# A change to a kernel

A Trainium2 kernel in raw Bass. Each change is traced through the code before it is run; then its result is given, and at the end why.

## The inputs

From the reference program:

~~~python
D_MODEL = 1024
BATCH = 1
SEQ = 512
DEPTH = 1
D_PLE = 256
RWKV_WIDTH = D_MODEL // 2
RWKV_HEAD = 64
RWKV_HEADS = RWKV_WIDTH // RWKV_HEAD
DECAY_LORA = 64
AAA_LORA = 64
GATE_LORA = 128
GN_EPS = RWKV_HEAD * 1e-5
DIFF_WIDTH = D_MODEL // 2
DIFF_HEADS = 4
DIFF_HEAD_DIM = DIFF_WIDTH // DIFF_HEADS // 2
SUBLN_EPS = 1e-5
Q_BLOCK = 128
D_FF = 4 * D_MODEL
NORM_EPS = 1e-6
RWKV_COLS = 3 * RWKV_WIDTH + DECAY_LORA + AAA_LORA + GATE_LORA
ATTN_COLS = 3 * DIFF_WIDTH
GATE_COLS = 2 * D_MODEL
IN_COLS = RWKV_COLS + ATTN_COLS + GATE_COLS
PLE_DIM = 256
EPS = 1e-6
GLA_HEADS = 4
GLA_DK = D_MODEL // 2 // GLA_HEADS
GLA_DV = D_MODEL // GLA_HEADS
GLA_RANK = 16
GLA_TAU = 16.0
GLA_CHUNK = 64
GLA_QK_W = GLA_HEADS * GLA_DK
GLA_V_W = GLA_HEADS * GLA_DV
ATT_GROUPS = ((128, 1), (512, 4), (2048, 16))
ATT_HEADS_PER_GROUP = 4
ATT_HEAD_DIM = 128
N_ATT_GROUPS = len(ATT_GROUPS)
N_ATT_HEADS = N_ATT_GROUPS * ATT_HEADS_PER_GROUP
ATT_W = ATT_HEADS_PER_GROUP * ATT_HEAD_DIM
def setup_inputs(seed=0):
    out = dict(first_inputs(seed))
    for name, value in second_inputs(seed + 1).items():
        if name != "x":
            out[name + "_2"] = value
    return out
def setup_inputs(seed=0):
    import zlib
    import numpy as np
    out = dict(_drawn_inputs(seed))
    spreads = {}
    factors = {'rwkv_w2': 8.0,
     'rwkv_a0': 3.804,
     'rwkv_a2': 4.272,
     'rwkv_k_k': 6.357,
     'rwkv_k_a': 3.326,
     'rwkv_lnx_w': 3.485,
     'rwkv_lnx_b': 8.0,
     'lam_k1': 2.745,
     'lam_k2': 4.305,
     'norm_ple_g': 7.851,
     'ln1_2': 4.016,
     'b_a_2': 3.345,
     'gla_gn_2': 22.068,
     'ln2_2': 12.078,
     'ln3_2': 200.0,
     'ln_f_2': 22.675,
     'p_2': 8.0,
     'w_pp_2': 8.0,
     'w_pg_2': 8.0,
     'rel_bias_2': 6.071}
    for name, (base, spread) in spreads.items():
        noise = np.random.default_rng([zlib.crc32(name.encode()), seed]).standard_normal(out[name].shape)
        drawn = base * np.exp(spread * noise) if base else spread * noise
        out[name] = jnp.asarray(drawn.astype(out[name].dtype))
    for name, factor in factors.items():
        out[name] = (out[name] * factor).astype(out[name].dtype)
    return out
~~~

## The kernel

This version passes the check below. Parts that the changes do not touch are left out, as marked.

~~~python
from contextlib import ExitStack
import numpy as np
import concourse.bass as bass
from concourse import mybir
F32 = mybir.dt.float32
F32R = mybir.dt.float32r
ALU = mybir.AluOpType
ACT = mybir.ActivationFunctionType
AX = mybir.AxisListType
T = 512
NEG = -1.0e30
RATIO = 0.4
VECS = [("g_mix", 8), ("mu", 14), ("w0", 4), ("a0", 4), ("k_k", 4), ("k_a", 4), ("r_k", 4),
        ("lnx_w", 4), ("lnx_b", 4), ("subln", 1), ("g_mlp", 8), ("g_ple", 8), ("g_fin", 8),
        ("ln1", 8), ("b_a", 4), ("gn", 8), ("ln2", 8), ("ln3", 8), ("ln_f", 8)]
VOFF = {}
_o = 0
for _n, _k in VECS:
    VOFF[_n] = (_o, _k)
    _o += _k
NVEC = _o
CONSTS = [("ident", 128), ("ones", 128), ("bones", 128), ("i64", 64), ("maskg", 128),
          ("m1t", 64), ("lvl", 384), ("mgla", 64), ("cmask", 512), ("alibi", 512), ("mblk", 128)]
COFF = {}
# ... lines 25 to 28 left out
NCONST = _o
class Sem:
    def __init__(self, handle):
        self.h = handle
        self.n = 0
class Op:
    def __init__(self, f, ns):
        self.f, self.ns = f, ns
class Lane:
    def __init__(self):
        self.items = []
        self.seen = {}
        self.t = 0.0
    def wait(self, *marks):
        for mark in marks:
            if mark is None:
                continue
            sem, n, t = mark
            self.t = max(self.t, t)
            if self.seen.get(id(sem), 0) < n:
                self.seen[id(sem)] = n
                self.items.append((None, sem, n))
    def do(self, op, sem=None, by=1, late=0.0):
        self.t += op.ns
        if sem is None:
            self.items.append((op.f, None, 0))
            return None
        sem.n += by
        self.items.append((op.f, sem, by))
        return (sem, sem.n, self.t + late)
    def play(self, eng):
        for f, sem, n in self.items:
            if f is None:
                eng.wait_ge(sem.h, n)
            elif sem is None:
                f(eng)
            else:
                f(eng).then_inc(sem.h, n)
class Banks:
    def __init__(self, n):
        self.free = {i: () for i in range(n)}
    def spare(self):
        return sum(ms is not None for ms in self.free.values())
    def take(self):
        at = {b: max([m[2] for m in ms] or [0.0]) for b, ms in self.free.items() if ms is not None}
        b = min(at, key=at.get)
        marks = self.free[b]
        self.free[b] = None
        return b, marks
    def release(self, b, *marks):
        self.free[b] = marks
def build_kernel(nc, A):
    ctx = ExitStack()
    with ctx:
        def sb(name, cols, dt=F32, rows=128):
            return ctx.enter_context(nc.sbuf_tensor(name, [rows, cols], dt))
        def sem(name):
            return Sem(ctx.enter_context(nc.semaphore(name)))
        s_pe, s_act, s_dve, s_pool = sem("s_pe"), sem("s_act"), sem("s_dve"), sem("s_pool")
        NRAW, NSPL = 4, 3
        W_AT = (0, 2, 7)
        s_raw = [sem(f"s_raw{i}") for i in range(NRAW)]
        s_io = {}
        PE, AC, DV, PO, SP = Lane(), Lane(), Lane(), Lane(), Lane()
        def pe(fs, *w):
            PE.wait(*w)
            for f in fs[:-1]:
                PE.do(f)
            return PE.do(fs[-1], s_pe, late=60.0)
        def act(f, *w):
            AC.wait(*w)
            return AC.do(f, s_act, late=200.0)
        def dve(f, *w):
            DV.wait(*w)
            return DV.do(f, s_dve, late=120.0)
        def pool(f, *w):
            PO.wait(*w)
            return PO.do(Op(f.f, 2 * f.ns), s_pool, late=120.0)
        def dma(dst, src, name, *w):
            if name not in s_io:
                s_io[name] = sem(name)
            SP.wait(*w)
            return SP.do(Op(lambda e: e.dma_start(dst, src), 1000.0), s_io[name], 16, late=2500.0)
        def free_size(a):
            n = 1
            for d in a.shape[1:]:
                n *= d
            return n
        def mm(out, lhsT, rhs, start=True, stop=True):
            n = free_size(rhs)
            if rhs.dtype == F32:
                n *= 4 if lhsT.shape[0] > 64 else 2
            return Op(lambda e: e.matmul(out, lhsT, rhs, start=start, stop=stop), max(80.0, 3 + n / 2.4))
        def tr(out, in_, ident):
            return Op(lambda e: e.transpose(out, in_, ident), 4 * 128 / 2.4)
        def fn(out, in_, func, **kw):
            extra = 135 * sum(kw.get(k) is not None and not isinstance(kw[k], float) for k in ("scale", "bias"))
            return Op(lambda e: e.activation(out, in_, func, **kw),
                      55 + 0.83 * free_size(out) + extra + 90 * ("accum_out" in kw))
        def dv(f, out, per, extra=70):
            return Op(f, extra + per * free_size(out))
        def tt(out, a, b, op):
            return dv(lambda e: e.tensor_tensor(out, a, b, op), out, 1.04)
        def ts(out, a, s1, op0, s2=None, op1=None):
            if op1 is None:
                return dv(lambda e: e.tensor_scalar(out, a, s1, None, op0=op0), out, 0.6, 120)
            return dv(lambda e: e.tensor_scalar(out, a, s1, s2, op0=op0, op1=op1), out, 0.6, 120)
        def cp(out, a):
            return dv(lambda e: e.tensor_copy(out, a), out, 0.6)
        def zero(out, v=0.0):
            return dv(lambda e: e.memset(out, v), out, 0.6)
        def rcp(out, a):
            return dv(lambda e: e.reciprocal(out, a), out, 6.2)
        def scan(out, mask, a):
            return dv(lambda e: e.tensor_tensor_scan(out, mask, a, 0.0, op0=ALU.mult, op1=ALU.add), out, 2.1)
        def ttr(out, a, b, scale, init, op0, op1, accum):
            return dv(lambda e: e.tensor_tensor_reduce(out=out, in0=a, in1=b, scale=scale, scalar=init, op0=op0,
                                                       op1=op1, accum_out=accum), out, 1.04, 100)
        def stt(out, a, s, b, op0, op1):
            return dv(lambda e: e.scalar_tensor_tensor(out=out, in0=a, scalar=s, in1=b, op0=op0, op1=op1), out,
                      1.04, 130)
        def table(name):
            return Op(lambda e: e.preload_act_table_set(name), 1300.0)
        def v3(a, n):
            return a.rearrange("p (a b) -> p a b", a=n)
        P = ctx.enter_context(nc.psum_tensor("P", [128, 8 * 512], F32))
        def bank(i, n=1):
            return P[:, 512 * i:512 * (i + n)]
        CST = sb("CST", NCONST)
        VEC = sb("VEC", NVEC)
        DVC = sb("DVC", 40)
        SML = sb("SML", 416)
        RAW = [sb(f"RAW{i}", 1024) for i in range(NRAW)]
        WHI = [sb(f"WHI{i}", 1024, F32R) for i in range(NSPL)]
        WLO = [sb(f"WLO{i}", 1024, F32R) for i in range(NSPL)]
        HH = sb("HH", 8 * T, F32R)
        HL = sb("HL", 8 * T, F32R)
        RS = sb("RS", T)[:, :]
        EYE = sb("EYE", 4, F32R, 4)
        NB = 61
        with nc.sbuf_tensor("AREN", [128, NB * 512], F32) as AREN:
            pass
        with ExitStack() as again:
            ARR = [again.enter_context(nc.sbuf_tensor(f"ARR{b}", [128, 512], F32R)) for b in range(NB)]
        def ar(b, n=1):
            assert b + n <= NB
            return AREN[:, 512 * b:512 * (b + n)]
        def cst(name):
            o, k = COFF[name]
            return CST[:, o:o + k]
        def vec(name, i=None):
            o, k = VOFF[name]
            if i is None:
                return VEC[:, o:o + k]
            return VEC[:, o + i:o + i + 1]
        ident = cst("ident")
        RCOLS = [12, 13] + [4 * w + 2 * jj + j for jj in range(2) for w in range(3) for j in range(2)]
# ... lines 186 to 204 left out
        def w_dma():
            n = wst["dma"]
            if n < len(w_order):
                wst["dma"] += 1
                name, i = w_order[n]
                s = n % NRAW
                if n >= NRAW:
                    SP.wait(w_lo[n - NRAW])
                w_raw[n] = SP.do(Op(lambda e: e.dma_start(RAW[s][:, :], A[name][i]), 2000.0), s_raw[s], 16, late=2500.0)
        def w_split():
            n = wst["split"]
            wst["split"] += 1
            s, h = n % NRAW, n % NSPL
            free = w_free.get(n - NSPL)
            w_hi[n] = act(fn(WHI[h][:, :], RAW[s][:, :], ACT.Copy), w_raw[n], free)
            def lower():
                yield (w_hi[n],)
                w_lo[n] = dve(tt(WLO[h][:, :], RAW[s][:, :], WHI[h][:, :].bitcast(F32), ALU.subtract), w_hi[n], free)
                w_dma()
            start(lower())
        def w_next():
            n = wst["use"]
            wst["use"] += 1
            while wst["split"] < min(n + NSPL, len(w_order)):
                k = wst["split"] - NSPL
                if (k >= 0 and k not in w_free) or wst["split"] not in w_raw:
                    break
                w_split()
            yield from until(lambda: n in w_lo)
            h = n % NSPL
            return n, WHI[h], WLO[h], (w_hi[n], w_lo[n])
        banks = Banks(8)
        live = []
        def spawn(*streams):
            live.extend([0.0, s_] for s_ in streams)
        def step(c):
            marks = next(c[1], StopIteration)
            if marks is StopIteration:
                live.remove(c)
            elif marks is None:
                return False
            else:
                c[0] = max([0.0] + [m[2] for m in marks if m is not None])
            return True
        pace = {"lead": 0.0, "ratio": 0.0}
        LEAD = 1500.0
# ... lines 251 to 265 left out
        def start(stream):
            c = [0.0, stream]
            live.append(c)
            step(c)
        def until(ready):
            while not ready():
                yield None
        def reuse(marks, k):
            if k < 0:
                return None
            yield from until(lambda: k in marks)
            return marks[k]
        ALL = slice(0, T)
        def row(out, wh, wl, wi, x, first, last, mark=False, cs=ALL):
            wsl = slice(128 * wi, 128 * (wi + 1))
            PE.wait(*x[2])
            PE.do(mm(out, wh[:, wsl], x[0][:, cs], start=first, stop=False))
            PE.do(mm(out, wh[:, wsl], x[1][:, cs], start=False, stop=False))
            f = mm(out, wl[:, wsl], x[0][:, cs], start=False, stop=last)
            return PE.do(f, s_pe, late=60.0) if last or mark else PE.do(f)
        def unit(w, blocks, evac, mark=None, cs=ALL):
# ... lines 287 to 322 left out
        def group(ops, *w):
            yield w
            yield from until(lambda: banks.spare() > 0)
            b, free = banks.take()
            d = pe(ops(bank(b)), *free, *w)
            return b, bank(b), d
        def rstd(out, src, scale, eps, done, *w):
            a = act(fn(out, src, ACT.Ln, scale=scale, bias=eps), done, *w)
            return act(fn(out, out, ACT.Exp, scale=-0.5), a), a
        class Cols:
            def __init__(self, a, b):
                self.at, self.end = 512 * a, 512 * b
            def __call__(self, n):
                v = AREN[:, self.at:self.at + n]
                self.at += n
                assert self.at <= self.end
                return v
# ... lines 340 to 350 left out
        EPS6, EPS5, EPSG = DVC[:, 38:39], DVC[:, 37:38], DVC[:, 36:37]
        m_eps = [pool(zero(a, v)) for a, v in ((EPS6, 1e-6), (EPS5, 1e-5), (EPSG, 64e-5))]
        omu = DVC[:, 6:20]
        m_omu = pool(ts(omu, vec("mu"), -1.0, ALU.mult, 1.0, ALU.add), m_v)
        subg = DVC[:, 20:21]
        m_subg = pool(ts(subg, vec("subln"), 0.8, ALU.mult), m_v)
        gl = DVC[:, 28:36]
        m_gl = pool(tt(gl, vec("g_fin"), vec("ln1"), ALU.mult), m_v)
        class Norm:
            def __init__(self, acc, *tmps, tail=0):
                self.acc, self.tmps, self.n, self.m, self.use = acc, tmps, 0, None, {}
                self.first, self.last, self.rs = 8 - tail, [], None
            def add(self, xs, *w, g=None, cs=ALL):
# ... lines 364 to 371 left out
                if n < self.first:
                    self.m = self.use[n] = pool(tt(self.acc, self.acc, t, ALU.add), sq, self.m)
                else:
                    self.last.append((t, sq, cs))
                return sq
            def total(self, cs=ALL):
                yield from until(lambda: self.n >= 8 and (self.first == 8 or any(l[2] == cs for l in self.last)))
                parts = [(self.acc, self.m)] + [l[0:2] for l in self.last if l[2] == cs]
                yield (m_c, *[m for _, m in parts])
                yield from until(lambda: banks.spare() > 0)
                b, free = banks.take()
                out = bank(b)[:, 0:cs.stop - cs.start]
                for i, (t, m) in enumerate(parts):
                    d = pe([mm(out, cst("ones"), t[:, cs], start=i == 0, stop=i == len(parts) - 1)], m_c, m, *free)
                return b, out, d
            def end(self, out, *w, cs=ALL):
                b, src, d = yield from self.total(cs)
                self.rs, rd = rstd(out, src, 1.0 / 1024, EPS6, d, *w)
                banks.release(b, rd)
        hblk = lambda j: (HH[:, T * j:T * (j + 1)], HL[:, T * j:T * (j + 1)])
        def arr(b):
            return ARR[b][:, :]
        def split(H, xs, g, *w):
            h = act(fn(H[0], xs, ACT.Copy, **({} if g is None else {"scale": g})), *w)
            yield (h,)
            if g is None:
                l = dve(tt(H[1], xs, H[0].bitcast(F32), ALU.subtract), h, *w)
            else:
                l = dve(stt(H[1], xs, g, H[0].bitcast(F32), ALU.mult, ALU.subtract), h, *w)
            return h, l
        HX = {}
        nrm1 = Norm(ar(8), ar(9), ar(10), ar(11))
        def at_once(gen):
            while True:
                try:
                    next(gen)
                except StopIteration as e:
                    return e.value
        for j in range(8):
            HX[j] = (*hblk(j), at_once(split(hblk(j), ar(j), vec("g_mix", j), m_x[j], m_v)))
            if j in W_AT:
                w_split()
                at_once(live.pop()[1])
        AC.wait(*m_eps)
        for j in range(8):
            nrm1.add(ar(j), m_x[j])
        m_eye = pool(cp(EYE[:, :], ident[0:4, 0:4]), m_c)
        u_at, at_free = {}, {}
        def ev_attn(i, b, out, done):
            h, w = divmod(i, 3)
            yield from until(lambda: nrm1.rs)
            free = yield from reuse(at_free, h - 2)
            yield nrm1.rs, free
            u_at[h, w] = dve(tt(ar(14 + 3 * (h % 2) + w), out, RS, ALU.mult), done, nrm1.rs, free)
            banks.release(b, u_at[h, w])
            yield (u_at[h, w],)
        def diff_attention():
            t0 = dve(ttr(SML[:, 256:320], SML[:, 0:64], SML[:, 64:128], 1.0, 0.0, ALU.mult, ALU.add, DVC[:, 2:3]),
                     m_lam)
            t1 = dve(ttr(SML[:, 320:384], SML[:, 128:192], SML[:, 192:256], 1.0, 0.0, ALU.mult, ALU.add,
                         DVC[:, 3:4]), m_lam)
            t2 = act(fn(DVC[:, 4:6], DVC[:, 2:4], ACT.Exp), t0, t1)
            nlam = DVC[:, 1:2]
            t3 = dve(tt(nlam, DVC[:, 5:6], DVC[:, 4:5], ALU.subtract), t2)
            m_nlam = dve(ts(nlam, nlam, -0.2, ALU.add), t3)
            OFF = [0, 128, 384, 768]
            KOF = [0, 512, 896, 1152]
            S = [AREN[:, 512 * 25 + 1280 * c:512 * 25 + 1280 * (c + 1)] for c in range(2)]
            PT = AREN[:, 512 * 22:512 * 22 + 1280]
            BIA, SQ, RO = ar(30), ar(31), ar(32)
            pt_free = tp_free = sq_free = vt_free = m_ttr = m_exp = None
            for h in range(4):
                q, k, v = (ar(14 + 3 * (h % 2) + w) for w in range(3))
                VT = ar(20 + h % 2)
                yield from until(lambda: (h, 2) in u_at)
                b, o, d = yield from group(lambda o: [tr(o[:, 128 * kb:128 * kb + 128], v[:, 128 * kb:128 * kb + 128],
                                                         ident) for kb in range(4)], m_c, u_at[h, 2])
                m_vt = act(fn(VT, o, ACT.Copy), d, vt_free)
                banks.release(b, m_vt)
                bia = dve(ts(BIA, cst("alibi"), 8.0 * 2.0 ** (-2.0 * (h + 1)), ALU.mult), m_c, m_ttr)
                ex = {}
                for c in range(2):
                    rows = slice(64 * c, 64 * c + 64)
                    for qb in range(4):
                        n = 128 * (qb + 1)
                        b, o, d = yield from group(
                            lambda o: [mm(o[:, 0:n], q[rows, 128 * qb:128 * qb + 128], k[rows, 0:n])],
                            u_at[h, 0], u_at[h, 1])
                        sl = S[c][:, OFF[qb]:OFF[qb] + n]
                        m_ttr = dve(ttr(sl, o[:, 0:n], BIA[:, 512 - n:512], 0.125, -3.0e38, ALU.add, ALU.max,
                                        SML[:, 384 + 4 * c + qb:385 + 4 * c + qb]), d, bia, tp_free, m_exp)
                        banks.release(b, m_ttr)
                    nm = dve(ts(SML[:, 392 + 4 * c:396 + 4 * c], SML[:, 384 + 4 * c:388 + 4 * c], -1.0, ALU.mult),
                             m_ttr)
                    for qb in range(4):
                        n = 128 * (qb + 1)
                        sl = S[c][:, OFF[qb]:OFF[qb] + n]
                        col = 4 * c + qb
                        ex[c, qb] = act(fn(sl, sl, ACT.Exp, bias=SML[:, 392 + col:393 + col],
                                           accum_out=SML[:, 400 + col:401 + col]), nm)
                at_free[h] = d
                m_exp = ex[1, 3]
                yield (m_exp,)
                r = dve(rcp(SML[:, 408:416], SML[:, 400:408]), ex[1, 3])
                r = dve(ts(SML[:, 412:416], SML[:, 412:416], nlam, ALU.mult), r, m_nlam)
                aw = []
                for qb in range(4):
                    n = 128 * (qb + 1)
                    s0, s1 = (S[c][:, OFF[qb]:OFF[qb] + n] for c in range(2))
                    m = dve(ts(s0, s0, SML[:, 408 + qb:409 + qb], ALU.mult), r)
                    aw.append(dve(stt(s0, s1, SML[:, 412 + qb:413 + qb], s0, ALU.mult, ALU.add), m))
                pts = []
                for kb in range(3, -1, -1):
                    b, o, tp_free = yield from group(
                        lambda o: [tr(o[:, 128 * (qb - kb):128 * (qb - kb + 1)],
                                      S[0][:, OFF[qb] + 128 * kb:OFF[qb] + 128 * kb + 128], ident)
                                   for qb in range(kb, 4)], *aw)
                    n = 512 - 128 * kb
                    pts.append(act(fn(PT[:, KOF[kb]:KOF[kb] + n], o[:, 0:n], ACT.Copy), tp_free, pt_free))
                    banks.release(b, pts[-1])
                b, o, d = yield from group(
                    lambda o: [mm(o[:, 128 * kb:512], VT[:, 128 * kb:128 * kb + 128],
                                  PT[:, KOF[kb]:KOF[kb] + 512 - 128 * kb], start=kb == 0, stop=kb == 3)
                               for kb in range(4)], *pts, m_vt)
                pt_free = vt_free = d
                m_o = act(fn(ar(57 + h), o, ACT.Copy), d)
                sq = act(fn(SQ, o, ACT.Square), d, sq_free)
                banks.release(b, sq)
                b, o, sq_free = yield from group(lambda o: [mm(o, cst("ones"), SQ)], sq)
                m, rd = rstd(RO, o, 1.0 / 128, EPS5, sq_free, m_ob.get(h - 1))
                banks.release(b, rd)
                m_ob[h] = dve(tt(ar(57 + h), ar(57 + h), RO, ALU.mult), m, m_o)
        cc, ufree, gst = {}, {}, {}
        m_ob = {}
        area = Cols(14, 57)
        Rf, Kf, Vf = (v3(ar(4 * i, 4), 4) for i in range(3))
        WA, GD = ar(12), ar(13)
        SW, EP, AA = area(2048), area(2080), area(2048)
        EPv = v3(EP, 32)
        EPj = EP.rearrange("p (j c b) -> p j c b", j=4, c=8)
        SWj, AAj = v3(SW, 4), v3(AA, 4)
        sizes = dict(kk=256, tmp=256, kp=256, ba=256, bon=256, BK=512, BH=512, AR=512, G=1024, T=256, Q=256, X=256,
                     AX=512, W=256, VU=512, BT=512, QT=256)
        bufs = [{n: area(k) for n, k in sizes.items()} for _ in range(2)]
        STs = [[area(128) for _ in range(4)] for _ in range(2)]
        usl = [area(513) for _ in range(2)]
        G2 = cst("alibi")
        CD = float(np.exp(-0.5))
        m_uz = [pool(zero(u[:, 0:1])) for u in usl]
        def ev_rwkv(i, b, out, done):
            j = RCOLS[i]
            u = usl[i % 2]
            free = yield from reuse(ufree, i - 2)
            m = dve(tt(u[:, 1:513], out, RS, ALU.mult), done, free)
            v = act(fn(ar(j), u[:, 1:513], ACT.Copy, scale=omu[:, j:j + 1]), m, m_omu)
            banks.release(b, m)
            yield m, v
            ufree[i] = cc[j] = dve(stt(ar(j), u[:, 0:512], vec("mu", j), ar(j), ALU.mult, ALU.add), v, m_uz[i % 2])
        def ev_gate(j, b, out, done):
            g = usl[j % 2][:, 1:513]
            yield from until(lambda: 13 in ufree)
            free = yield from reuse(gst, j - 2)
            m = dve(tt(g, out, RS, ALU.mult), done, free, ufree[13])
            banks.release(b, m)
            yield (m,)
            gst[j] = dma(A["gates"][j], g, f"d_g{j % 2}", m)
# ... lines 538 to 540 left out
        def rwkv_all():
# ... lines 542 to 548 left out
            glob["sg"] = act(fn(GD, GD, ACT.Sigmoid), cc[13])
            glob["one"] = pool(zero(EPv[:, :, 0:1], 1.0), *ob)
            glob["s0"] = [pool(zero(s[0]), *ob) for s in STs]
            for j in range(4):
                b, o, d = yield from group(lambda o: [mm(o, w2[0:64, j, :], WA[0:64, :])], th, m_w2)
# ... lines 554 to 561 left out
            for j in range(4):
                ep[j] = act(fn(EPj[:, j, :, 1:65], v3(SWj[:, j, :], 8), ACT.Exp, scale=-CD), sc[j])
                em[j] = act(fn(SWj[:, j, :], SWj[:, j, :], ACT.Exp, scale=CD), ep[j])
        rws = [slice(0, 64), slice(64, 128)]
        c64 = lambda v: v.rearrange("p j (c t) -> p j c t", c=2)
        jp = [(j, p) for j in range(2) for p in range(2)]
        units = [(j, p, h) for j in range(2) for h in range(2) for p in range(2)]
        class Pair:
            def __init__(self, jj):
                self.jj = jj
                self.B = B = bufs[jj]
                self.js = slice(2 * jj, 2 * jj + 2)
                self.v2 = {n: v3(B[n], 2) for n in ("kk", "tmp", "kp", "ba", "bon", "W")}
                self.BK = B["BK"].rearrange("p (j s t) -> p j s t", j=2, s=4)
                self.BH = B["BH"].rearrange("p (j s t) -> p j s t", j=2, s=4)
                self.AR = B["AR"].rearrange("p (j x c t) -> p j x c t", j=2, x=2, c=2)
                self.rel = {(n, -1): None for n in ("BK", "BH", "AR", "tmp")}
                self.front_done = {}
            def col(self, n):
                return vec(n)[:, self.js].unsqueeze(2).to_broadcast([128, 2, 128])
            def front(self):
# ... lines 583 to 590 left out
                for q in range(4):
                    tk = slice(128 * q, 128 * q + 128)
                    Rq, Kq, Aq = Rf[:, js, tk], Kf[:, js, tk], AAj[:, js, tk]
                    epq = EPj[:, js, 2 * q:2 * q + 2, :]
# ... lines 595 to 610 left out
                    fr = [self.rel[n, q - 1] for n in ("BK", "BH", "AR")]
                    m_r = pool(tt(self.AR[:, :, 1, :, :], c64(Rq), epq[:, :, :, 1:65], ALU.mult), *rm, *ep.values(),
                               *fr)
                    m_kk = dve(tt(B["kk"], B["kk"], B["tmp"], ALU.mult), m2)
# ... lines 615 to 618 left out
                    m_b = dve(tt(self.BK[:, :, 0:4:3, :], c64(v2["ba"]), emq, ALU.mult), m_ba)
                    bh = [pool(tt(BHf[:, :, 128 * p:128 * p + 128], BKf[:, :, 128 * p:128 * p + 128],
                                  epq[:, :, p, 64:65].to_broadcast([128, 2, 128]), ALU.mult), m_b, m_k)
                          for p in range(2)]
                    m4 = pool(tt(v2["tmp"], Rq, v2["kp"], ALU.mult), m_kk, m_kp, *rm)
                    m4 = pool(tt(v2["tmp"], v2["tmp"], col("r_k"), ALU.mult), m4)
                    ba_free, kk_free, kp_free = m_b, m_a, m4
                    self.front_done[q] = (m_a, m_r, m_b, m_k, bh, m4)
                    yield (m_b,)
            def core(self):
                jj, B, js, v2, col = self.jj, self.B, self.js, self.v2, self.col
                BK, BH, AR = self.BK, self.BH, self.AR
                Gv = B["G"].rearrange("p (h j c x t) -> p h j c x t", h=2, j=2, c=2, x=2)
                VU = B["VU"].rearrange("p (j c n) -> p j c n", j=2, c=2)
                BT = B["BT"].rearrange("p (j c n) -> p j c n", j=2, c=2)
                AX = v3(B["AX"], 4)
# ... lines 635 to 639 left out
                kj = lambda a, j, p, h: v3(a, 4)[rws[h], 2 * j + p, :]
                Gu = lambda rows, j, p, h, x: Gv[rows, h, j, p, x, :]
                ST = STs[jj]
                i64b = cst("i64").unsqueeze(1).to_broadcast([128, 4, 64])
# ... lines 644 to 650 left out
                for q in range(4):
                    tk = slice(128 * q, 128 * q + 128)
                    Rq, Vq = Rf[:, js, tk], Vf[:, js, tk]
                    epq = EPj[:, js, 2 * q:2 * q + 2, :]
# ... lines 655 to 661 left out
                    for h in range(2):
# ... lines 663 to 667 left out
                        banks.release(b, gm[-1])
                    mt, mq = [], []
                    for h in range(2):
                        b, o, d = yield from group(
# ... lines 672 to 675 left out
                        for p in range(2):
                            mq.append(pool(tt(Qm_h[rws[p], :, h, :], Gv[rws[p], h, :, p, 0, :],
                                              cst("m1t")[rws[p]].unsqueeze(1).to_broadcast([64, 2, 64]),
                                              ALU.mult), gm[h], fr["Q"], (s_pool, s_pool.n, 0.0)))
                    self.rel["BK", q] = d
                    m_T = dve(tt(v3(Tm, 4), v3(Tm, 4), i64b, ALU.add), *mt)
                    m_Q = pool(tt(v3(Qm, 4), v3(Qm, 4), i64b, ALU.add), *mq)
                    b, o, d = yield from group(
                        lambda o: [tr(v3(o, 4)[:, j, :], AR[:, j, 0, :, :], ident) for j in range(2)]
                        + [mm(v3(o, 4)[rws[1 - p], 2 + j, :], Vq[:, j, 64 * p:64 * p + 64], ident) for j, p in jp],
                        m_a, *vm)
                    m_AX = act(fn(AX[:, :, 0:64], v3(o[:, 0:256], 4), ACT.Copy), d, fr["AX"])
                    mvt = [act(fn(VU[rws[1 - p], :, p, :], v3(o, 4)[rws[1 - p], 2:4, :], ACT.Copy), d, fr["VU"])
                           for p in range(2)]
                    banks.release(b, mvt[-1])
# ... lines 691 to 693 left out
                    self.rel["BH", q] = d
                    m_bt = act(fn(B["BT"], o, ACT.Copy), d, fr["BT"])
                    banks.release(b, m_bt)
                    b, o, d = yield from group(
                        lambda o: [mm(th(o[:, 0:256], j, p, h), Gu(rws[1 - p], j, p, h, 0),
                                      VU[rws[1 - p], j, p, 64 * h:64 * h + 64]) for j, p, h in units], *mvt, *gm)
                    m_X1 = act(fn(AX[:, :, 64:128], v3(o[:, 0:256], 4), ACT.Copy), d)
                    banks.release(b, m_X1)
                    b, o, d = yield from group(lambda o: [mm(o[:, 0:256], cst("bones"), B["tmp"])], m4)
                    self.rel["tmp", q] = d
                    m_bon = dve(tt(v2["bon"], v3(o[:, 0:256], 2), Vq, ALU.mult), d, *vm, fr["bon"])
                    banks.release(b, m_bon)
                    m_bon = pool(tt(v2["bon"], v2["bon"], col("lnx_b"), ALU.add), m_bon)
                    for lev in range(1, 6):
                        b, o, d = yield from group(
# ... lines 709 to 724 left out
                        banks.release(b, m_Q)
                    m_dg = [pool(tt(TmD[:, :, p, :], cst("i64").unsqueeze(1).to_broadcast([128, 2, 64]),
                                    epq[:, :, p, 64:65].to_broadcast([128, 2, 64]), ALU.mult), fr["T"])
                            for p in range(2)]
# ... lines 729 to 732 left out
                    o4 = v3(o, 4)
                    m_W = act(fn(v3(B["W"], 4), o4[:, :, 0:64], ACT.Copy), d, fr["W"])
                    m_U = [act(fn(VU[rws[p], :, p, :].rearrange("p j (h t) -> p j h t", h=2),
                                  o4[rws[p], :, 64:128].rearrange("p (j h) t -> p j h t", j=2), ACT.Copy), d, fr["VU"])
                           for p in range(2)]
                    banks.release(b, m_U[-1])
# ... lines 739 to 756 left out
                    fr["BT"] = d
                    m_N = act(fn(Xm, o[:, 0:256], ACT.Copy), d, fr["X"])
                    banks.release(b, m_N)
                    for p in range(2):
# ... lines 761 to 773 left out
                    def outputs(o):
                        o = v3(o[:, 0:256], 2)
                        fs = []
                        for j, p, h in units:
                            oo = o[rws[h], j, 64 * p:64 * p + 64]
                            fs.append(mm(oo, v3(ST[(2 * q + p) % 4], 2)[rws[h], j, :], kj(QT, j, p, h), stop=False))
                            fs.append(mm(oo, VU[:, j, p, 64 * h:64 * h + 64], Gu(slice(0, 128), j, p, h, 1),
                                         start=False))
                        return fs
                    b, o, d = yield from group(outputs, *m_QT, *m_U, st[min(2 * q + 1, 7)])
                    fr["QT"] = fr["VU"] = fr["G"] = d
                    y, sq = B["W"], B["Q"]
                    m_y = act(fn(y, o[:, 0:256], ACT.Copy), d, w_free_)
                    banks.release(b, m_y)
                    b, o, d = yield from group(lambda o: [mm(o[:, 0:256], cst("bones"), y)], m_y)
# ... lines 789 to 794 left out
                    fr["Q"] = m = dve(tt(y, y, sq, ALU.mult), m2)
                    m = pool(tt(v2["W"], v2["W"], col("lnx_w"), ALU.mult), m)
                    fr["bon"] = m = pool(tt(y, y, B["bon"], ALU.add), m, m_bon)
                    b, o, d = yield from group(
                        lambda o: [mm(v3(o[:, 0:256], 2)[:, j, :], G2[:, 128 * (2 * jj + j):128 * (2 * jj + j) + 128],
# ... lines 800 to 818 left out
        XB = 44
        HO, HM, m_gates, x_m, m_gin, mg, mt = {}, {}, [], {}, {}, {}, {}
        def gate_in():
            yield from until(lambda: (3, 0) in oa and (3, 1) in oa and 15 in gst)
            SP.wait(gst[14], gst[15], oa[3, 0], oa[3, 1])
            for j in range(8):
                for w in (1, 0):
                    m_gin[j, w] = dma(ar(20 + 2 * j + w), A["gates"][8 * w + j], f"d_gi{2 * j + w}")
                x_m[j] = dma(ar(XB + j), A["xT"][:, T * j:T * (j + 1)], f"d_x{j}")
                yield ((None, 0, m_gin[j, 0][2] + 500.0),)
                for w in (1, 0):
                    g = ar(20 + 2 * j + w)
                    mg[j, w] = act(fn(g, g, ACT.Sigmoid), m_gin[j, w])
        def o_split(k, *w):
            if k < 4:
                ms = yield from split(hblk(k), ar(k), None, *w)
            else:
                ms = yield from split(hblk(k), ar(53 + k), subg, m_ob[k - 4], m_subg, *w)
            HO[k] = (*hblk(k), ms)
        def o_splits():
            yield from until(lambda: unit.part)
            half = unit.part
            yield (half,)
            for k in range(4, 8):
                yield from o_split(k, half)
            yield from until(lambda: (3, 0) in oa and (3, 1) in oa and m_gates)
            for k in range(4):
                yield from o_split(k, *m_gates, oa[3, 0], oa[3, 1])
        TM = [36, 37, 56]
        def ev_pb(j, b, out, done):
            t = ar(TM[j % 3])
            yield from until(lambda: (j, 1) in mg)
            last = yield from reuse(HM, j - 3)
            yield (mg[j, 1],)
            mt[j] = dve(tt(t, out, ar(21 + 2 * j), ALU.mult), done, mg[j, 1], *(last or ((),))[-1])
            banks.release(b, mt[j])
            yield (mt[j],)
        def ev_pa(j, b, out, done):
            g, t, H = ar(20 + 2 * j), ar(TM[j % 3]), (arr(4 + j), arr(12 + j))
            yield from until(lambda: (j, 0) in mg and j in mt)
            yield mg[j, 0], mt[j]
            m = dve(tt(g, out, g, ALU.mult), done, mg[j, 0])
            banks.release(b, m)
            m = (dve if j == 7 else pool)(tt(t, t, g, ALU.add), m, mt[j])
            yield (m,)
            HM[j] = (*H, (yield from split(H, t, None, m)))
        def merge1():
            def half(w, j, ks, ev):
                yield from unit(w, [(k, HO, k) for k in ks], lambda b, out, done: ev(j, b, out, done))
# ... lines 868 to 880 left out
        def out_units(HM, g_next, nrm, H2):
            def ev(j, b, out, done):
                xs = ar(XB + j)
                x_m[j] = dve(tt(xs, xs, out, ALU.add), done, x_m[j])
                banks.release(b, x_m[j])
                yield (x_m[j],)
                H2[j] = (*hblk(j), (yield from split(hblk(j), xs, vec(g_next, j), x_m[j])))
                nrm.add(xs, x_m[j])
            yield from units8(8, HM, ev, lead=2)
        def load_p(src, at, HP, *w):
            for k in range(2):
                m = dma(ar(at + k), A[src][:, T * k:T * (k + 1)], f"d_{src}{k}", *w)
                yield (m,)
                H = (arr(at + 2 + k), arr(at + 4 + k))
                HP[k] = (*H, (yield from split(H, ar(at + k), None, m)))
        def embed(HP, ev):
            for c in range(2):
                w = yield from w_next()
                for o in range(4):
                    yield from unit(w, [(2 * o + k, HP, k) for k in range(2)],
                                    lambda b, out, done, j=4 * c + o: ev(j, b, out, done))
                w_free[w[0]] = unit.last
        def mlp(H, nrm, g_next, nrm2, H3):
            acc, used, r2 = {}, {}, []
            rs2 = ar(55)
            def square_rs():
                yield from nrm.end(RS)
                r2.append(dve(tt(rs2, RS, RS, ALU.mult), nrm.rs))
            spawn(square_rs())
            for qt in range(4):
                HD = {}
                def ev1(j, b, out, done, qt=qt, HD=HD):
                    u = 8 * qt + j
                    r, h, D = ar(16 + u % 3), ar(19 + u % 3), (arr(j), arr(8 + j))
                    free = yield from reuse(used, u - 3)
                    m = act(fn(r, out, ACT.Relu), done, free)
                    mh = pool(tt(h, r, r, ALU.mult), m)
                    hi = act(fn(D[0], r, ACT.Square), m)
                    banks.release(b, m)
                    yield m, mh
                    lo = used[u] = dve(tt(D[1], h, D[0].bitcast(F32), ALU.subtract), hi, mh)
                    HD[j] = (*D, (hi, lo))
                def ev2(j, b, out, done, qt=qt):
                    a = ar(22 + j)
                    if qt == 0:
                        acc[j] = act(fn(a, out, ACT.Copy), done)
                    else:
                        acc[j] = dve(tt(a, a, out, ALU.add), done, acc[j])
                    banks.release(b, acc[j])
                    yield (acc[j],)
                    if qt == 3:
                        yield from until(lambda: r2)
                        yield (r2[0],)
                        xs, H3_ = ar(XB + j), (arr(22 + j), arr(38 + j) if j < 6 else arr(50 + j))
                        m = dve(tt(a, a, rs2, ALU.mult), acc[j], r2[0])
                        x_m[j] = dve(tt(xs, xs, a, ALU.add), m)
# ... lines 937 to 939 left out
                yield from units8(8, HD, ev2)
        def gate_units(H, nrm, pw, after, halves=False):
            free = {}
            def ev(j, b, out, done, cs=ALL):
# ... lines 944 to 952 left out
                yield m, m2
                m2 = (dve if j == 7 else pool)(tt(g, g, ar(30 + j)[:, cs], ALU.mult), m2, pw[j])
                yield (m2,)
                x_m[j] = free[j] = dve(tt(xs, xs, g, ALU.add), m2, x_m[j])
# ... lines 957 to 962 left out
            w = yield from w_next()
            for cs in (slice(0, T // 2), slice(T // 2, T)):
                yield from unit(w, [(k, H, k) for k in range(8)], lambda b, out, done: ev(7, b, out, done, cs), cs=cs)
        HX2, pw2, at_x1, m_rs = {}, {}, {}, {}
        nrm3 = Norm(ar(3), ar(4), ar(5))
        nrm4 = Norm(ar(6), ar(7), ar(8))
        PWT = [15, 19, 20, 21]
        def ev_pw(j, b, out, done):
            m = act(fn(ar(30 + j), out, ACT.Copy), done)
            m_pw[j] = m
            banks.release(b, m)
            yield (m,)
        def ev_pw2(j, b, out, done):
            t = ar(PWT[j % 4])
            free = yield from reuse(pw2, j - 4)
            yield done, free
            m = act(fn(t, out, ACT.Copy), done, free)
            banks.release(b, m)
            yield (m,)
            pw2[j] = dma(A["pw2"][j], t, f"d_pw{j % 4}", m)
        def after1(j, cs):
            xs = ar(XB + j)
            at_x1[j] = list((yield from split(hblk(j), xs, gl[:, j:j + 1], m_gl, x_m[j])))
            HX2[j] = (*hblk(j), tuple(at_x1[j]))
            at_x1[j].append(nrm3.add(xs, x_m[j]))
            at_x1[j].append(nrm4.add(xs, x_m[j], g=vec("g_fin", j)))
# ... lines 989 to 1020 left out
        BIAS = AREN[:, 512 * 52:512 * 56]
        DKS = float(128 ** -0.5)
        LSE = SML[:, 0:48]
        u_gl, gl_free, m_O = {}, {}, {}
        u_dl, dl_free, m_og, m_ls, m_ttr = {}, {}, {}, {}, {}
        att = {}
        def bia(n, k=None):
            g, h = divmod(n, 4)
            return BIAS[:, 256 * h:256 * h + 256] if g == 0 else BIAS[:, 512 * (g + 1) + 128 * h:][:, 0:128]
        def biases():
            yield from until(lambda: 7 in HX2)
            RB, OH = ar(24), ar(28, 2)
            m_rb = dma(RB[0:33, 0:12], A["rel"], "d_rel", x_m[7])
            m_oh = dma(OH[0:33, 0:896], A["oneh"], "d_oneh", x_m[7])
            m_wa2.append(dma(WA2[0:16, :], A["w_a2"], "d_wa2", x_m[7]))
            ms = []
            for g, (w, at, n) in enumerate(((384, 0, 256), (256, 384, 128), (256, 640, 128))):
                b, o, d = yield from group(lambda o: [mm(o[0:4, 0:w], RB[0:33, 4 * g:4 * g + 4], OH[0:33, at:at + w])],
                                           m_rb, m_oh)
                t, rows = ar(30 + g)[0:4, 0:w], A["bsh"][4 * g:4 * g + 4, 0:128 * w]
                m = act(fn(t, o[0:4, 0:w], ACT.Copy, scale=float(128 ** 0.5)), d)
                banks.release(b, m)
                yield (m,)
                m = dma(rows.rearrange("h (p w) -> h p w", p=128), t.unsqueeze(1).to_broadcast([4, 128, w]),
                        f"d_bs{g}", m)
                yield (m,)
                src = rows[:, 127:127 + 128 * (w - 1)].rearrange("h (p w) -> p h w", p=128)[:, :, 0:n]
                to = BIAS[:, 0:1024] if g == 0 else BIAS[:, 512 * (g + 1):512 * (g + 2)]
                ms.append(dma(v3(to, 4), src, f"d_bl{g}", m))
            att["lh"] = d
            yield tuple(ms)
            att["bias"] = dve(tt(v3(BIAS[:, 1536:2048], 4), v3(BIAS[:, 1536:2048], 4),
                                 cst("mblk").unsqueeze(1).to_broadcast([128, 4, 128]), ALU.add), *ms)
        HA, WA2 = ar(59), ar(60)
        m_wa2 = []
        def ev_ha(j, b, out, done):
            yield from until(lambda: m_rs)
            yield (m_rs[0],)
            u_gl["ha"] = dve(tt(HA[0:16, :], out[0:16, :], RS[0:16, :], ALU.mult), done, m_rs[0])
            banks.release(b, u_gl["ha"])
            yield (u_gl["ha"],)
        def ev_gla(i, b, out, done):
            h, w = divmod(i, 4)
            yield from until(lambda: m_rs)
            u_gl[h, w] = dve(tt(ar(4 * (h % 2) + w), out, RS, ALU.mult), done, m_rs[0], gl_free.get(h - 2))
            banks.release(b, u_gl[h, w])
            yield (u_gl[h, w],)
        def gla():
            S, E, D, KO, KT, AT = ar(8), ar(9), ar(11), ar(12), ar(15), ar(16)
            VT = ar(13, 2).rearrange("p (t n) -> p t n", t=4)
            KTv, ATv = v3(KT, 4), v3(AT, 4)
            ST = v3(AREN[:, 512 * 17:512 * 17 + 2048], 8)
            SQ, RO = [ar(21), ar(22)], ar(23)
            ONE = cst("ones")[:, 0:1]
            f = dict.fromkeys(("S", "E", "D", "KO", "KT", "VT", "ST", "SQ", "RO"))
            yield from until(lambda: "x1" in m_rs and 7 in pw2 and "ha" in u_gl)
            f["AT"] = pool(zero(AT), *x_m.values())
            f["KT"] = pw2[4]
            f["ST"], f["SQ"] = pw2[6], pw2[7]
            for h in range(4):
# ... lines 1081 to 1087 left out
                m = act(fn(E, E, ACT.Ln, bias=ONE), act(fn(E, E, ACT.Exp, scale=-1.0), m))
                m = dve(tt(S, S, E, ALU.subtract), m, m2)
                m = dve(scan(S, cst("cmask"), S), m)
                m_e = act(fn(E, S, ACT.Exp, scale=1.0 / 16), m)
                S8 = v3(S, 8)
                m_d = dve(tt(v3(D, 8), S8[:, :, 63:64].to_broadcast([128, 8, 64]), S8, ALU.subtract), m, f["D"])
                m_n = act(fn(S, S, ACT.Exp, scale=-1.0 / 16), m_d)
                m_d = act(fn(D, D, ACT.Exp, scale=1.0 / 16), m_d)
# ... lines 1096 to 1158 left out
        DIL = [1, 4, 16]
        perm = lambda a, g: a if g == 0 else a.rearrange("p (j c) -> p c j", c=DIL[g])
        inord = lambda a, g: a if g == 0 else a.rearrange("p (c j) -> p c j", c=DIL[g])
        def ev_dil(i, b, out, done):
            n, w = divmod(i, 3)
            g = n // 4
            u_dl[n, w] = dve(tt(inord(ar(24 + 3 * (n % 2) + w), g), perm(out, g), perm(RS, g), ALU.mult),
                             done, m_rs[0], dl_free.get(n - 2), att["lh"])
            banks.release(b, u_dl[n, w])
            yield (u_dl[n, w],)
        def dilated():
            VT, PP, PT = ar(30), ar(31, 2), ar(33, 2)
            f = dict.fromkeys(("VT", "PP", "PT"))
            yield from until(lambda: (0, 2) in u_dl and 3 in gl_free and "bias" in att)
            for n in range(12):
# ... lines 1174 to 1182 left out
                MX, NM, SS, RC = (SML[:, c0 + 4 * i:c0 + 4 * i + 4] for i in range(4))
# ... lines 1184 to 1246 left out
            L = v3(ar(24, 3)[0:4, :], 3)
# ... lines 1248 to 1254 left out
            Z = ar(27)[0:4, :]
# ... lines 1256 to 1268 left out
            LS = [(arr(28 + g)[0:4, :], arr(31 + g)[0:4, :]) for g in range(3)]
# ... lines 1270 to 1272 left out
            for h in range(4):
# ... lines 1274 to 1283 left out
                H = (arr(4 + h), arr(8 + h))
                HT[h] = (*H, (yield from split(H, ar(h), None, m)))
        HT = {}
        HG = {}
# ... lines 1288 to 1303 left out
        def cols2():
            spawn(dilated())
            yield from units8(1, HX2, ev_ha)
            yield from units8(16, HX2, ev_gla, lambda j: j < 8 or j // 4 - 2 in gl_free)
            yield from units8(36, HX2, ev_dil, lambda j: "lh" in att and (j < 6 or j // 3 - 2 in dl_free))
            yield from units8(8, HX2, ev_hr, lambda j: 7 in m_O)
        HM2 = {}
        gt, gfin, mm2 = {}, {}, {}
        def ev_g2(j, w, b, out, done):
            g = ar(56 + (2 * j + w) % 4)
            free = hr_z[7] if j < 2 else (yield from reuse(gfin, 2 * (j - 2) + w))
            m = dve(tt(g, out, RS, ALU.mult), done, m_rs[0], free)
            gt[j, w] = act(fn(g, g, ACT.Sigmoid), m)
            banks.release(b, m)
            yield (m,)
        def ev_y(j, w, b, out, done):
# ... lines 1320 to 1331 left out
            H = (arr(j), arr(32 + j)) if j < 4 else (arr(24 + j), arr(20 + j))
# ... lines 1333 to 1349 left out
        def after2(j, cs):
            nrm5.add(ar(XB + j), x_m[j], cs=cs)
            xg[j, cs.start] = act(fn(ar(8 + j)[:, cs], ar(XB + j)[:, cs], ACT.Copy, scale=vec("ln_f", j)), x_m[j])
            yield ()
        def results():
            for cs, step in ((slice(0, T // 2), 4), (slice(T // 2, T), 2)):
                rs = ar(6)[:, cs]
                yield from nrm5.end(rs, cs=cs)
                yield (nrm5.rs,)
                for j in range(0, 8, step):
                    ms = [(pool if i % 4 == 1 else dve)(tt(ar(8 + i)[:, cs], ar(8 + i)[:, cs], rs, ALU.mult), nrm5.rs,
                                                        xg.get((i, 0)), xg.get((i, cs.start)))
                          for i in range(j, j + step)]
                    dma(v3(A["yT"], 8)[:, j:j + step, cs], v3(ar(8, 8), 8)[:, j:j + step, cs], f"d_y{j}_{cs.start}", *ms)
        def block2():
            yield from cols2()
            yield from merge2()
            H2, H3, m_pw2 = {}, {}, {}
            n2, n3 = (Norm(ar(52), ar(53), ar(54)) for _ in range(2))
            yield from out_units(HM2, "ln2", n2, H2)
            yield from until(lambda: 7 in H2)
            for j in range(8):
                m_pw2[j] = dma(ar(30 + j), A["pw2"][j], f"d_pr{j}", pw2[j], x_m[7])
            yield from mlp(H2, n2, "ln3", n3, H3)
            spawn(results())
            yield from gate_units(H3, n3, m_pw2, after2, halves=True)
        def program():
            yield from block1()
            yield from block2()
# ... lines 1379 to 1382 left out
            def _(e):
                SP.play(e)
            @block.tensor
            def _(e):
                PE.play(e)
            @block.scalar
            def _(e):
                AC.play(e)
            @block.vector
            def _(e):
                DV.play(e)
            @block.gpsimd
            def _(e):
                PO.play(e)
def tile_w(w):
    k, n = w.shape
    kb = k // 1024
    w = w.reshape(kb, 8, 128, n // 128, 128).transpose(0, 3, 2, 1, 4)
    return np.ascontiguousarray(w.reshape(kb * (n // 128), 128, 1024))
def tile_k(w, nk):
    k, n = w.shape
    per = 8 // nk
    w = w.reshape(nk, 128, n // (128 * per), per, 128).transpose(2, 1, 3, 0, 4)
    return np.ascontiguousarray(w.reshape(n // (128 * per), 128, 1024))
def feat(a):
    t, f = a.shape
    return np.ascontiguousarray(a.T.reshape(f // 128, 128, t).transpose(1, 0, 2).reshape(128, -1))
def cols(v):
    return v.reshape(-1, 128).T
# ... lines 1412 to 1424 left out
        same = s // (2 * m) == j[None, :] // (2 * m)
        lv.append(same & (s % (2 * m) >= m) & (j[None, :] % (2 * m) < m))
    c["lvl"] = np.concatenate(lv, 1) * 1.0
    same = s // 2 == j[None, :] // 2
# ... lines 1429 to 1436 left out
def one_hots():
    out = []
    for top, w, dil in ((255, 384, 1), (127, 256, 4), (127, 256, 16)):
        lag = top - np.arange(w)
        ok = (lag >= 0) & (lag <= 128)
        n = np.maximum(lag, 0) * dil
        nf = np.maximum(n, 1).astype(np.float32)
        large = 16 + (np.log(nf / 16) / np.log(2048 / 16) * 16).astype(np.int32)
        b = np.where(n < 16, n, np.minimum(large, 31))
        b = np.where(ok, b, 32)
        out.append((np.arange(33)[:, None] == b[None, :]).astype(np.float32))
    return np.ascontiguousarray(np.concatenate(out, 1))
# ... lines 1449 to 1488 left out
SCRATCH = [("gates", (16, 128, T)), ("pw2", (8, 128, T)), ("bsh", (12, 128 * 384))]
def kernel(**inputs):
# ... lines 1491 to 1494 left out
    for name, a in lay_out(inputs).items():
        arrays[f"in_{name}_dram"] = a
        A[name] = nc.dram_tensor(f"in_{name}_dram", a.shape, mybir.dt.from_np(a.dtype), kind="ExternalInput").ap()
    for name, shape in SCRATCH:
        A[name] = nc.dram_tensor(f"s_{name}", shape, F32, kind="Internal").ap()
    A["yT"] = nc.dram_tensor("out_0_dram", (128, 8 * T), F32, kind="ExternalOutput").ap()
# ... lines 1501 to 1505 left out
~~~

## The check

Each version is built for the chip and then run in the instruction-level simulator with its race detector on. The run must end, and the outputs must be finite and agree with the reference within bounds. A version can fail by a data race, a semaphore race, a deadlock, NaN or inf, wrong values, a read of memory that it has not written, or a refusal by the build. The simulator fills memory that was never written with NaN and refuses most reads of bytes that still belong to an earlier tile.

## Change 1, to the kernel above

~~~diff
--- before.py
+++ after.py
@@ -439,7 +439,9 @@
             S = [AREN[:, 512 * 25 + 1280 * c:512 * 25 + 1280 * (c + 1)] for c in range(2)]
             PT = AREN[:, 512 * 22:512 * 22 + 1280]
             BIA, SQ, RO = ar(30), ar(31), ar(32)
-            pt_free = tp_free = sq_free = vt_free = m_ttr = m_exp = None
+            QS, KS, KL = (arr(33), arr(34)), (arr(35), arr(36)), arr(37)
+            rows2 = (slice(0, 64), slice(64, 128))
+            qk_free = pt_free = tp_free = sq_free = vt_free = m_ttr = m_exp = None
             for h in range(4):
                 q, k, v = (ar(14 + 3 * (h % 2) + w) for w in range(3))
                 VT = ar(20 + h % 2)
@@ -450,13 +452,24 @@
                 banks.release(b, m_vt)
                 bia = dve(ts(BIA, cst("alibi"), 8.0 * 2.0 ** (-2.0 * (h + 1)), ALU.mult), m_c, m_ttr)
                 ex = {}
+                yield u_at[h, 0], u_at[h, 1]
+                ms = []
                 for c in range(2):
-                    rows = slice(64 * c, 64 * c + 64)
+                    own, other = rows2[c], rows2[1 - c]
+                    mq = act(fn(QS[c][own], q[own], ACT.Copy), u_at[h, 0], qk_free)
+                    mk = act(fn(KS[c][own], k[own], ACT.Copy), u_at[h, 1], qk_free)
+                    yield (mk,)
+                    ms.append((mq, mk, act(fn(KS[c][other], k[own], ACT.Copy), mk),
+                               dve(tt(QS[c][other], q[own], QS[c][own].bitcast(F32), ALU.subtract), mq),
+                               dve(tt(KL[own], k[own], KS[c][own].bitcast(F32), ALU.subtract), mk)))
+                for c in range(2):
+                    rows = rows2[c]
                     for qb in range(4):
                         n = 128 * (qb + 1)
                         b, o, d = yield from group(
-                            lambda o: [mm(o[:, 0:n], q[rows, 128 * qb:128 * qb + 128], k[rows, 0:n])],
-                            u_at[h, 0], u_at[h, 1])
+                            lambda o: [mm(o[:, 0:n], QS[c][:, 128 * qb:128 * qb + 128], KS[c][:, 0:n], stop=False),
+                                       mm(o[:, 0:n], QS[c][rows, 128 * qb:128 * qb + 128], KL[rows, 0:n],
+                                          start=False)], *ms[c])
                         sl = S[c][:, OFF[qb]:OFF[qb] + n]
                         m_ttr = dve(ttr(sl, o[:, 0:n], BIA[:, 512 - n:512], 0.125, -3.0e38, ALU.add, ALU.max,
                                         SML[:, 384 + 4 * c + qb:385 + 4 * c + qb]), d, bia, tp_free, m_exp)
@@ -469,6 +482,7 @@
                         col = 4 * c + qb
                         ex[c, qb] = act(fn(sl, sl, ACT.Exp, bias=SML[:, 392 + col:393 + col],
                                            accum_out=SML[:, 400 + col:401 + col]), nm)
+                qk_free = d
                 at_free[h] = d
                 m_exp = ex[1, 3]
                 yield (m_exp,)
~~~

### Trace

1. The diff, hunk by hunk.
- Hunk 1 names `QS = (arr(33), arr(34))`, `KS = (arr(35), arr(36))` and `KL = arr(37)`. These are five [128, 512] F32R SBUF tensors. It also adds `rows2` and the mark `qk_free`.
- Hunk 2 adds per head and per `c` three ScalarE copies (`QS[c][own]`, `KS[c][own]`, `KS[c][other]`) and two VectorE subtracts (`QS[c][other]`, `KL[own]`). One fp32 score matmul becomes two F32R matmuls into `o[:, 0:n]`, and the waits become `*ms[c]`. It touches `s_act`, `s_dve`, `s_pe` and one bank per group.
- Hunk 3 sets `qk_free = d` after both `c` loops.

2. Do blocks 33 to 37 overlap anything live? `ARR[b]` is allocated after `AREN` is freed, so it aliases `ar(b)`.
- Attention uses blocks 14-19 for q, k, v and 20-21 for `VT`.
- `PT` covers columns 11264 to 12544 and `S` covers 12800 to 15360, which is blocks 25-29.
- `BIA, SQ, RO` are blocks 30-32 and the outputs are 57-60. Blocks 33-37 are clear of all of these.
- `area = Cols(14, 57)` spans 33-37 too: `EP` runs from column 9216 to 11296, `AA` to 13344, and `bufs[0]` (6400 columns) to 19744. That covers columns 16896 to 19456.
- The RWKV writers of `area` must come after attention. The printed `pool(zero(EPv[:, :, 0:1], 1.0), *ob)` waits on `ob`, whose definition is left out.
- The printed `m_ob[3]` follows `sq_free`, a matmul later in PE order than every score matmul. The tensor engine page of the Trainium skill states that matmuls start and end in program order, so that mark also covers the last read of 33-37.
- `usl` starts after 7168 + 6176 + 12800 + 1024 = 27168 columns, in block 53, so `m_uz` does not touch the new blocks.

3. Is every byte written before it is read?
- For c = 0, `own` = 0:64. `QS[0][0:64]` comes from `mq`, `QS[0][64:128]` from the first subtract, `KS[0][0:64]` from `mk`, `KS[0][64:128]` from the third copy, and `KL[0:64]` from the second subtract.
- For c = 1 the halves swap, and `KL[64:128]` is written.
- All writes cover 512 columns under the `ARR` names that the matmuls read. The second matmul reads `KL[rows]` with `rows = rows2[c]`, the half written for that `c`.
- `ms[c]` holds all five marks, so every read is covered.

4. Do the values match q·k?
- The first matmul contracts over 128 partitions: own rows give qhi·khi, and other rows give qlo·khi, since `KS[c][other]` is a second copy of `k[own]`.
- The second adds qhi·klo over 64 partitions. Only qlo·klo is dropped, as in `row`.
- For qb = 0, n = 128, lhsT columns are 0:128. For qb = 2, n = 384, they are 256:384. For qb = 3, n = 512, they are 384:512, filling one bank of 2 KiB.
- The first `mm` has `start=True` and the second `start=False`, so the second accumulates on columns the first just wrote.

5. Are the overwrites at head h+1 ordered after the reads of head h?
- `qk_free = d` is the group c = 1, qb = 3. PE order carries that back to all eight groups.
- `mq` and `mk` wait on `qk_free`. The third copy waits on `mk`, and the subtracts wait on `mq` and `mk`, so all five writes follow it.
- The VectorE read `QS[c][own].bitcast(F32)` of head h precedes the groups that wait on `ms[c]`, so it precedes `qk_free` too.
- At h = 0 `qk_free` is None and `Lane.wait` skips it.

6. Is q, k still protected from `ev_attn` of head h+2?
- The readers of `ar(14 + 3*(h % 2) + w)` for w = 0 and 1 (q and k) are now ScalarE and VectorE instead of PE.
- `at_free[h] = d` waits on `ms[1]`. An earlier group on the PE lane waited on `ms[0]`, so `d` implies both.
- The removed waits `u_at[h, 0], u_at[h, 1]` reappear on `mq` and `mk`. The subtracts inherit them through those marks.
- `until(lambda: (h, 2) in u_at)` precedes the lookup. The old code indexed the same keys a few lines later, so at most the timing differs; the emission order in `units8` is left out.

7. Semaphores and deadlock.
- Every new wait names a mark already issued on its lane, and each engine increments its own semaphore by 1 in queue order.
- `yield (mk,)` holds no bank, since `banks.release(b, m_vt)` came before. No cycle forms.

8. Are the start partitions of the new operands legal?
- `tt(QS[c][other], q[own], QS[c][own]...)` has both inputs at partition 0 (c = 0) or 64 (c = 1) and the output on the other half.
- The vector engine page of the Trainium skill says the back end compares only the start partitions of the SBUF inputs, and these agree. The hang clause needs inputs in different quadrants and does not apply.
- The copy `KS[c][other] <- k[own]` moves 64 partitions by 64 on ScalarE. The Trainium skill does not say whether this shift is allowed, so a small build risk stays open.
- In the matmuls lhsT and rhs start at the same partition, 0 or 64, both allowed row positions. The output starts at partition 0 with 128 columns.

9. Can the two matmuls of one group collide in the bank?
- The pair is a 128-row matmul (rows 0-127), followed by a 64-row matmul at row tile 0 or 64, both into bank `b` over all four quadrants.
- `pe` issues the first with `PE.do(f)` and no semaphore, then the second at once. No wait sits between them.
- The PSUM page of the Trainium skill states that different row tiles may not access one bank at the same time and that software must synchronise them. Its measured case is two row tiles of one tiling mode.
- Here the modes differ, and the second tile's rows are a subset of the first's. The tensor engine notes tie overlap to differing row groups, and these row groups share rows, so the concurrent case does not arise from the printed lines.
- Across groups, banks change through `banks.take()` with the `free` marks. Consecutive groups end on a 64-row tile and begin on the full array.
- A detector that keys only on tile position could still flag c = 1, where row 64 follows row 0.

10. Weighing.
- No fault is certain on the printed lines. Data flow, initialisation and arithmetic close in steps 3 to 6.
- First among the open risks is a bank conflict report for the 128-row and 64-row pair. Second is a build refusal of the partition-shifted F32R writes or the 64-row F32R matmul.
- The riskiest new data access is the overwrite of `QS`, `KS` and `KL` at the next head. It is closed by `qk_free = d` waited on by `mq` and `mk`.
- The forecast is a pass.

Verdict before the run: it passes the check (chance of passing: 66 in 100).

### Result

The version passed the check.

## Why change 1 passed

A near version failed with a data race:

~~~text
RaceCondition: Serialization hazard (Pool instruction with Q7 core 4 writing SBUF partitions 64-79 then Pool instruction with Q7 core 0 writing SBUF partitions 64-79): the earlier instruction is Pool instruction #21 and engine Pool is only synchronized with Pool instructions through #18 when the current instruction issues; two Q7 cores both reading, or both writing, the same 16 SBUF partitions at the same time can corrupt data and hang the Pool engine (seen on trn2 hardware). Make the Pool engine wait for the earlier instruction's completion before it issues the current one.
Earlier instruction:
[cut]
~~~

From that version to this one:

~~~diff
--- before.py
+++ after.py
@@ -460,5 +460,5 @@
                     mk = act(fn(KS[c][own], k[own], ACT.Copy), u_at[h, 1], qk_free)
                     yield (mk,)
-                    ms.append((mq, mk, pool(cp(KS[c][other], KS[c][own].bitcast(F32)), mk),
+                    ms.append((mq, mk, act(fn(KS[c][other], k[own], ACT.Copy), mk),
                                dve(tt(QS[c][other], q[own], QS[c][own].bitcast(F32), ALU.subtract), mq),
                                dve(tt(KL[own], k[own], KS[c][own].bitcast(F32), ALU.subtract), mk)))
~~~

The weakest place is the copy that fills `KS[c][other]`, whose output starts 64 partitions away from its input. The passing version issues it on ScalarE, `act(fn(KS[c][other], k[own], ACT.Copy), mk)`, so the change adds no Pool instruction.

The near version used `pool(cp(KS[c][other], KS[c][own].bitcast(F32)), mk)`. For c = 0 the output starts at partition 64. Q7 cores count from the operand's start partition, so core 0 writes partitions 64-79. An instruction starting at partition 0 gives those partitions to core 4.

The deciding rule comes from the message: two cores must not write the same 16 partitions unless Pool has waited for the earlier instruction. The Trainium skill, GPSIMD Engine Reference, likewise says that consecutive Pool instructions are no barrier between cores.

The copy waited only on `mk`. That mark reaches back through `u_at` and `nrm1.rs` to the Pool adds of `nrm1`, likely #18. Instruction #21 is likely the second `pool(zero(u[:, 0:1]))` of `m_uz`, which covers 128 partitions and lies outside that chain.

The passing kernel's own half-partition Pool write, `Qm_h[rws[p], :, h, :]`, carries the wait `(s_pool, s_pool.n, 0.0)`. The near copy lacked it; no run of that copy with the wait added is shown.

The reuse of `QS`, `KS` and `KL` across heads is held by `qk_free = d`.

The trace in hindsight. Steps 3 to 6 decided it: `ms[c]` and `qk_free` order the accesses to `QS`, `KS` and `KL` within attention, and `at_free[h]` the overwrite of q and k.

Step 2 has false numbers. "`bufs[0]` (6400 columns) to 19744": `sizes` sums to 6656, so it ends at 20000. "27168 columns, in block 53": 7168 + 6176 + 13312 + 1024 = 27680, in block 54. Both conclusions of that step survive.

Step 2 rested on the left-out `ob`, and step 6 on `units8`. Step 9 guessed that shared rows prevent overlap.

The result settles that the build accepts the shifted F32R writes and the 64-row F32R matmul, and that the detector reports no bank conflict. It does not settle how either behaves when run on the chip. Step 8 examined the shifted copy for legality, not for why ScalarE avoids the Pool hazard.

To carry over. When a change adds a Pool instruction whose operand starts at a partition other than 0, check that Pool first waits for its earlier instructions that write the partitions it writes, or read the partitions it reads, from another Q7 core, even when they touch other tensors. A wait on the data producer alone does not cover this when the earlier Pool instruction lies outside the chain that the producer's mark reaches back through.
